# A change to a kernel

A Trainium2 kernel in Tile. Each change is traced through the code before it is run; then its result is given, and at the end why.

## The inputs

From the reference program:

~~~python
D_MODEL = 1024
BATCH = 1
SEQ = 256
DEPTH = 2
CHUNK = 64
HEAD_DIM = 128
MIX_WIDTH = D_MODEL
RET_WIDTH = MIX_WIDTH // 2
SB_WIDTH = MIX_WIDTH - RET_WIDTH
N_RET_HEADS = RET_WIDTH // HEAD_DIM
N_SB_HEADS = SB_WIDTH // HEAD_DIM
D_FF = ((8 * D_MODEL // 3 + 255) // 256) * 256
SB_BLOCK = 128
ROPE_BASE = 10000.0
EPS = 1e-6
IN_WIDTHS = (RET_WIDTH, RET_WIDTH, RET_WIDTH, RET_WIDTH, SB_WIDTH, SB_WIDTH, SB_WIDTH)
IN_WIDTH = sum(IN_WIDTHS)
IN_SPLITS = tuple(int(c) for c in np.cumsum(IN_WIDTHS)[:-1])
GRID_W = 64
CTX_LEN = 256
N_MOD = 9
D_FF_2 = int(math.ceil(8 * D_MODEL / 3 / 128)) * 128
FFN_RES = 0.5
NEG_INF = -1e30
A_WIDTH = D_MODEL // 4
A_HEADS = 4
A_HEAD_DIM = A_WIDTH // A_HEADS
CHUNK_2 = 128
B_WIDTH = D_MODEL // 2
B_HEADS = 4
B_V_DIM = B_WIDTH // B_HEADS
B_QK_DIM = B_V_DIM // 2
C_WIDTH = D_MODEL // 4
C_HEAD_DIM = 64
C_HEADS = C_WIDTH // C_HEAD_DIM
C_KV_HEADS = 2
C_GROUP = C_HEADS // C_KV_HEADS
WINDOW = 128
BLK = 128
W_UV_A = 2 * A_WIDTH
def setup_inputs(seed=0):
    out = dict(first_inputs(seed))
    for name, value in second_inputs(seed + 1).items():
        if name != "x":
            out[name + "_2"] = value
    return out
def setup_inputs(seed=0):
    import zlib
    import numpy as np
    out = dict(_drawn_inputs(seed))
    spreads = {}
    factors = {'ret_norm_g': 5.776,
     'sb_norm_g': 3.325,
     'norm2_g': 3.087,
     'final_g': 2.813,
     'norm_pre_2': 4.546,
     'norm_post_2': 5.186,
     'gmlp_v_gain_2': 25.357,
     'gmlp_b_s_2': 73.425,
     'diff_subln_2': 200.0,
     'swa_sink_2': 8.0}
    for name, (base, spread) in spreads.items():
        noise = np.random.default_rng([zlib.crc32(name.encode()), seed]).standard_normal(out[name].shape)
        drawn = base * np.exp(spread * noise) if base else spread * noise
        out[name] = __import__('jax').numpy.asarray(drawn.astype(out[name].dtype))
    for name, factor in factors.items():
        out[name] = (out[name] * factor).astype(out[name].dtype)
    return out
~~~

## The kernel

This version passes the check below. Parts that the changes do not touch are left out, as marked.

~~~python
import math
from contextlib import ExitStack
import numpy as np
import concourse.bass as bass
import concourse.tile as tile
from concourse import mybir
from concourse._compat import with_exitstack
F32 = mybir.dt.float32
F32R = mybir.dt.float32r
I32 = mybir.dt.int32
AF = mybir.ActivationFunctionType
ALU = mybir.AluOpType
AX = mybir.AxisListType
PSUM = bass.MemoryType.PSUM
P = 128
D = 1024
S = 256
KT = D // P
DEPTH = 2
DFF = 2816
NJ = DFF // P
EPS = 1e-6
NMOD = 9
IN1 = 3584
GC = 256
GW = 1024
R_SLOTS = 5
# ... lines 28 to 42 stand in the diff
C_TRI = 0
C_VALID = 128
C_NEG = 256
# ... lines 46 to 53 left out
TABLES = (("base", N_BASE), ("rope1", N_ROPE1), ("sb1", N_SB1), ("c2", N_C2), ("dec", N_DEC))
def const_tables():
    f = np.float32
    t = {n: np.zeros((P, w), f) for n, w in TABLES}
# ... lines 58 to 64 stand in the diff
    rope1[:64, C_COS1:C_COS1 + S] = rope1[64:, C_COS1:C_COS1 + S] = np.cos(ang)
    rope1[:64, C_SIN1:C_SIN1 + S] = np.sin(ang)
    rope1[64:, C_SIN1:C_SIN1 + S] = -np.sin(ang)
    i = np.arange(P)
# ... lines 69 to 101 left out
        self.start = None
        self.hl = None
class Unit:
# ... lines 105 to 111 stand in the diff
        super().__init__()
        self.name, self.prio = name, prio
    def add(self, pe, fn, grans=(), deps=()):
        u = Unit(pe, fn, tuple(grans), tuple(deps), self)
        for g in u.grans:
            g.left += 1
        self.append(u)
        return u
def plan(streams, r_slots):
    pos = {s: 0 for s in streams}
    t = 0.0
    order, grans = [], []
# ... lines 124 to 127 left out
    while any(pos[s] < len(s) for s in streams):
        best = None
        for s in streams:
# ... lines 131 to 144 left out
            for g in u.grans:
# ... lines 146 to 153 left out
                    n_new += 1
                    start = max(start, rdy)
                else:
# ... lines 157 to 163 stand in the diff
        _, s, u, start = best
        pos[s] += 1
        for g in u.grans:
            if g.idx is None:
                g.idx = len(grans)
# ... lines 169 to 187 left out
def tile_two_blocks(ctx: ExitStack, tc, io, out):
    nc = tc.nc
    V, A, PE, G = nc.vector, nc.scalar, nc.tensor, nc.gpsimd
    ctx.enter_context(tc.manual_schedule())
    cpool = ctx.enter_context(tc.tile_pool(name="cpool", bufs=1))
    raw_p = ctx.enter_context(tc.tile_pool(name="raw_p", bufs=RAW_SLOTS))
    hl_p = ctx.enter_context(tc.tile_pool(name="hl_p", bufs=R_SLOTS))
    wk = ctx.enter_context(tc.tile_pool(name="wk", bufs=1))
    sm = ctx.enter_context(tc.tile_pool(name="sm", bufs=4))
    ps_mm = ctx.enter_context(tc.tile_pool(name="ps_mm", bufs=8, space=PSUM))
# ... lines 198 to 219 stand in the diff
        return wk.tile(shape, F32, tag="t1k", name=name, bufs=4)
    def at_ps(shape, name):
        return ps_mm.tile(shape, F32, tag="mm", name=name)
    def mm_ps(shape, name):
        return ps_mm.tile(shape, F32, tag="mm", name=name)
    def st_ps(name):
        return ps_mm.tile([P, 512], F32, tag="mm", name=name)
    WIDTH = {"m": P, "k": GC, "row": 512}
    def wsl(g, part, k, c0, n):
        w = WIDTH[g.kind]
        return g.hl[:, part, k * w + c0:k * w + c0 + n]
    def mm3(ps, lh, ll, rh, rl, first, last):
        PE.matmul(ps, lh, rh, start=first, stop=False)
        PE.matmul(ps, lh, rl, start=False, stop=False)
        PE.matmul(ps, ll, rh, start=False, stop=last)
# ... lines 235 to 244 left out
    def rsqrt_small(v):
# ... lines 246 to 249 left out
        V.tensor_single_scalar(y.bitcast(I32), v.bitcast(I32), 1, op=ALU.logical_shift_right)
# ... lines 251 to 253 left out
        for _ in range(3):
# ... lines 255 to 263 left out
    def rstd_from(ps, n, inv):
        v = sm.tile([P, 16], F32, tag="rs_v", name="rs_v")[:, :n]
        V.tensor_scalar(v, ps, inv, EPS, op0=ALU.mult, op1=ALU.add)
        return rsqrt_small(v)
    def bcast(rb, y):
# ... lines 269 to 363 stand in the diff
                y = ytile[c]
                ps = mm_ps([P, 2, S], "mm_c")
                proj(ps[:, 0, :], gg[j], y)
                proj(ps[:, 1, :], gu[j], y)
                sg = t1k([P, S], "sg")
                A.activation(sg, ps[:, 0, :], AF.Silu)
                a = t1k([P, S], "a")
                V.tensor_mul(a, sg, ps[:, 1, :])
                if j == 0:
                    abox["t"] = wk.tile([P, 4, 2, S], F32R, tag=f"B{c}", name=f"a{c}")
                hl = abox["t"][:, j % 4]
                A.copy(hl[:, 0, :], a)
# ... lines 376 to 386 stand in the diff
            if j >= 2 and j % 2 == 0:
                row(j // 2 - 1)
        return row(NJ // 2 - 1)
    def load_m(ap, n):
        return [Gran(ap[:, i * P:(i + 1) * P].rearrange("(k p) n -> p k n", p=P), "m") for i in range(n)]
    def load_k(ap, n):
        return [[Gran(ap[512 * e:512 * (e + 1), i * GC:(i + 1) * GC].rearrange("(k p) n -> p k n", p=P), "k")
                 for e in range(2)] for i in range(n)]
    def load_rows(ap, n):
        return [[Gran(ap[i * GC:(i + 1) * GC, 512 * e:512 * (e + 1)].rearrange("(k p) n -> p k n", p=P), "row")
                 for e in range(2)] for i in range(n)]
    def load_mix(ap, n, kcols):
        return [load_k(ap[:, i * GC:(i + 1) * GC], 1)[0] if i in kcols else load_m(ap[:, i * GC:(i + 1) * GC], 2)
                for i in range(n)]
    sx = Stream("x", 2)
# ... lines 402 to 425 stand in the diff
        rows = t2k([P, 4, P], "rows")
        r0, r1, r2, r3 = (rows[:, i, :] for i in range(4))
        def ld(r, at, src, n):
            G.dma_start(r[at:at + n, :], src)
# ... lines 430 to 441 left out
        lp = t2k([P, DEPTH, 4, 64], "lp")
        G.dma_start(lp.rearrange("p l i d -> p (l i d)"),
                    io["diff_lambda_2"].rearrange("l i d -> (l i d)").unsqueeze(0).to_broadcast([P, DEPTH * 256]))
        G.dma_start(sinkt.rearrange("p l h -> p (l h)"),
# ... lines 446 to 453 stand in the diff
        for r, (at, m) in zip(rows, n):
# ... lines 455 to 466 stand in the diff
        sl = sm.tile([P, DEPTH, 2], F32, tag="sl", name="sl", bufs=1)
        V.tensor_reduce(sl, pr, axis=AX.X, op=ALU.add)
        el = sm.tile([P, DEPTH, 2], F32, tag="el", name="el", bufs=1)
        A.activation(el, sl, AF.Exp)
        for l in range(DEPTH):
            li = 0.8 - 0.6 * math.exp(-0.3 * l)
            V.scalar_tensor_tensor(lamt[:, l:l + 1], el[:, l, 0:1], li, el[:, l, 1:2],
# ... lines 474 to 507 stand in the diff
                    post = vecs[:, V_POST + (l * 3 + j) * 8:V_POST + (l * 3 + j) * 8 + 8]
# ... lines 509 to 523 stand in the diff
        V.tensor_sub(o[:, 1, k:k + n, :], src, o[:, 0, k:k + n, :])
    def block1_layer(l, dep):
        gw = load_mix(io["w_in"][l], IN1 // GC, (4, 5, 12, 13))
        B = {}
        def alloc1():
            kq = wk.tile([P, 2, 4, S], F32, tag="k2", name="kq")
            vg = wk.tile([P, 2, 4 * S], F32, tag="v2", name="vg1")
            skq = wk.tile([P, 2, 4, S], F32, tag="A0", name="skq")
            svo = wk.tile([P, 2, 4 * S], F32, tag="A1", name="svo")
            B["rk"], B["rq"], B["sk"], B["sq"] = kq[:, 0], kq[:, 1], skq[:, 0], skq[:, 1]
            B["rv"] = vg[:, 0].rearrange("p (b n) -> p b n", b=2)
# ... lines 535 to 541 stand in the diff
            def fn():
                ps = mm_ps([P, 2, S], "mm_c")
                for m in range(2):
                    proj(ps[:, m, :], gw[gi][m], ytile[X])
# ... lines 546 to 548 left out
                dst = B[name][:, 2 * hb:2 * hb + 2, :]
                t2 = t2k([P, 2, S], "rt")
# ... lines 551 to 557 left out
        def plain(name, gi, scale):
            def fn():
                ps = mm_ps([P, 2, S], "mm_c")
                for m in range(2):
                    proj(ps[:, m, :], gw[gi][m], ytile[X])
                hb = gi % 2
                dst = B[name][:, 2 * hb:2 * hb + 2, :]
                if name == "rg":
                    A.activation(dst, ps, AF.Silu)
                elif scale != 1.0:
                    A.mul(dst, ps, scale)
                else:
                    A.copy(dst, ps)
            return fn
        def tokm(name, gi):
            def fn():
                ps = mm_ps([P, 2, GC], "mm_c")
                proj_t(ps, gw[gi], ytile[X])
                hb = gi % 2
                A.copy(B[name][:, :, hb * GC:(hb + 1) * GC], ps)
            return fn
        order = [(rope("rk", 2), 2, "rk0"), (rope("rq", 0), 0, "rq0"), (tokm("rv", 4), 4, "rv0"),
                 (rope("rk", 3), 3, "rk1"), (rope("rq", 1), 1, "rq1"), (tokm("rv", 5), 5, "rv1"),
                 (plain("sk", 10, 1.0), 10, "sk0"), (plain("sq", 8, 128 ** -0.5), 8, "sq0"),
                 (tokm("sv", 12), 12, "sv0"), (plain("sk", 11, 1.0), 11, "sk1"),
                 (plain("sq", 9, 128 ** -0.5), 9, "sq1"), (tokm("sv", 13), 13, "sv1"),
# ... lines 584 to 589 stand in the diff
            PE.matmul(ps[:, P:S], v[:, 1, h * P:(h + 1) * P], w[:, S:S + P], start=False, stop=True)
        def scores(ps, k, q, h):
            PE.matmul(ps[:, 0:S], k[:, h, 0:P], q[:, h, :], start=True, stop=True)
            PE.matmul(ps[:, S:S + P], k[:, h, P:S], q[:, h, P:S], start=True, stop=True)
# ... lines 594 to 615 left out
        def head_stats(src, name):
            def f():
                ps = st_ps("st_h")
                for h in range(4):
                    for b in range(2):
                        PE.matmul(ps[:, 2 * h + b:2 * h + b + 1], B[src][:, h, b * P:(b + 1) * P], onec[:, 0:1],
                                  start=True, stop=True)
                B[name] = rstd_from(ps[:, :8], 8, 1.0 / P)
            return f
        sbu = []
        for h in range(4):
# ... lines 627 to 633 stand in the diff
                A.activation(e, e, AF.Exp, scale=-1.0)
                A.activation(e, e, AF.Ln, bias=1.0)
                sp = t2k([P, 384], "sp")
# ... lines 637 to 660 left out
        def rapply():
            otile[X] = wk.tile([P, 2, KT, S], F32R, tag="y0", name="o0")
            for hb in range(2):
                rb = st_ps("st_rb")
# ... lines 665 to 673 left out
        def sapply():
            for hb in range(2):
                rb = st_ps("st_rb")
# ... lines 677 to 690 left out
        usa = sat.add(8 * MM4 / 2, sapply, deps=[(us, 1800.0)])
        go = load_rows(io["w_out"][l], 4)
        for i in range(4):
            dep = [(ura, 2500.0)] if i == 0 else ([(usa, 2500.0)] if i == 2 else ())
# ... lines 695 to 724 stand in the diff
        nk = 4 if c == X else 2
        n = nk * P
        n0 = nk - 2
        half = slice(S, 2 * S) if c == X else slice(0, S)
        ev = {}
# ... lines 730 to 748 left out
        def step(name, fn, g, deps=(), after=None):
# ... lines 750 to 766 left out
        def roped(name, gi, dst_of, scale, nop, deps=()):
            box = {}
            def fn():
                if name == "kb0":
                    alloc()
                ps = colps(gi)
                t = dst_of() if c == H else t2k([P, 2, S], "kr")
                if scale == 1.0:
                    A.copy(t, ps)
                else:
                    A.mul(t, ps, scale)
                box["t"] = t
# ... lines 779 to 782 left out
            def fn():
                ps = mm_ps([P, 2, GC], "mm_c")
                proj_t(ps, gw[7 + i], ytile[c])
                A.copy(K2["v"][:, n0:n0 + 2, i * GC:(i + 1) * GC], ps)
# ... lines 787 to 789 left out
            def fn():
                ps = colps(9)
                t = t2k([P, 2, S], "kcr")
                A.copy(t, ps)
                box["t"] = t
            def after():
                t = box["t"]
                ps = at_ps([P, 512], "at_t")
# ... lines 798 to 806 left out
            def fn():
                ps = mm_ps([P, 2, GC], "mm_c")
                proj_t(ps, gw[1], ytile[c])
                vf = B["gv"]
                A.activation(vf, ps, AF.Gelu_apprx_tanh)
                v = vf.rearrange("p b n -> p (b n)").rearrange("p (a d) -> p a d", d=64)
                q = t2k([P, 8, 64], "t2")
                V.tensor_mul(q, v, v)
                ss = sm.tile([P, 8], F32, tag="gss", name="gss", bufs=2)
                V.tensor_reduce(ss, q, axis=AX.X, op=ALU.add)
                r = rstd_from(ss, 8, 1.0 / 64)
                V.tensor_mul(v, v, r.unsqueeze(2).to_broadcast([P, 8, 64]))
                V.tensor_mul(vf, vf, K2["vg"].unsqueeze(1).to_broadcast([P, 2, GC]))
            step("v", fn, gw[1])
        def uvu():
            def fn():
                A.activation(B["gu"], colps(0), AF.Gelu_apprx_tanh)
# ... lines 824 to 832 left out
        if c == H or l == DEPTH - 1:
# ... lines 834 to 851 left out
            late.append(lambda: main.add(4 * MM, wst))
        uvv()
        roped("qb0", 2, lambda: B["q"][:, 0:2, :], 0.125, 1)
        uvu()
# ... lines 856 to 863 stand in the diff
                V.scalar_tensor_tensor(m, extra, -1.0, m, op0=ALU.mult, op1=ALU.min)
            s = sm.tile([P, 1], F32, tag="s", name="s", bufs=8)
            A.activation(p[:, :n], ps[:, :n], AF.Exp, bias=m, accum_out=s)
            if extra is not None:
                e = sm.tile([P, 1], F32, tag="e", name="e", bufs=8)
                A.activation(e, extra, AF.Exp, bias=m)
                return p, (s, e)
            return p, (s, None)
# ... lines 872 to 878 left out
        def transpose_w(w, wt, b):
            ps = at_ps([P, 4, P], "at_t")
            for j in range(nk):
                PE.transpose(ps[:, j, :], w[:, j * P:(j + 1) * P], ident)
            A.copy(wt[:, :nk, b * P:(b + 1) * P], ps[:, :nk, :])
        items = []
# ... lines 885 to 895 stand in the diff
                    V.scalar_tensor_tensor(r1, r1, -1.0, lamt[:, l:l + 1], op0=ALU.mult, op1=ALU.mult)
                    V.tensor_scalar_mul(p1[:, :n], p1[:, :n], r1)
                    V.scalar_tensor_tensor(p0[:, :n], p0[:, :n], r0, p1[:, :n], op0=ALU.mult, op1=ALU.add)
                    B["w"] = B.get("w", []) + [p0]
                def trp(h=h, b=b):
                    if b == 0:
                        B["wt", h] = wk.tile([P, 4, S], F32, tag="wt", name="wt", bufs=2)
# ... lines 903 to 921 left out
        for v in range(2):
            for g in range(2):
                for b in range(2):
                    hh = v * 2 + g
                    def sc(v=v, g=g, b=b, hh=hh):
                        ps = at_ps([P, 512], "at_s")
                        PE.matmul(ps[:, :n], B["qc"][v * 64:v * 64 + 64, g, b * P:(b + 1) * P],
# ... lines 929 to 935 stand in the diff
                        B["w"] = B["w"] + [p]
                    def trp(hh=hh, b=b):
                        if b == 0:
                            B["wtc", hh] = wk.tile([P, 4, S], F32, tag="wt", name="wtc", bufs=2)
# ... lines 940 to 948 left out
                    items.append((MM4 * n / 256, sc, d, (tr, trp), (avc, [], None) if b == 1 else None))
        scu = []
        extra = list(kvdeps)
        def add_sc(i):
# ... lines 953 to 958 stand in the diff
            tv = sat.add(0, items[i][3][0], deps=[(scu[i], 1500.0)])
            if i + DIST < len(items):
                add_sc(i + DIST)
            tu = sat.add(nk * MM, items[i][3][1], deps=[(tv, 1500.0)])
            todo, post = post, []
            for f in todo:
                last = f()
# ... lines 966 to 973 left out
        while post:
            todo, post = post, []
            for f in todo:
                last = f()
        def gm():
# ... lines 979 to 987 left out
            V.tensor_mul(tf, tf, B["gu"])
# ... lines 989 to 993 left out
        def bapply():
            for hb in range(2):
                rb = st_ps("st_rb")
                bcast(rb, B["brs"][:, 4 * hb:4 * hb + 4])
                V.scalar_tensor_tensor(B["bo"][:, 2 * hb:2 * hb + 2, :], B["bo"][:, 2 * hb:2 * hb + 2, :],
                                       subg[:, l:l + 1], rb.rearrange("p (j n) -> p j n", j=2),
                                       op0=ALU.mult, op1=ALU.mult)
# ... lines 1001 to 1007 stand in the diff
              load_rows(io["ffn_w_down_2"][l, 0], 11))
        gw = load_mix(io["w_in_2"][l], 10, (1, 7, 8))
        qcw = io["w_in_2"][l][:, 4 * GC:5 * GC].rearrange("(k p) (v g d) -> p k v g d", p=P, v=2, g=2)
        gw[4] = [Gran([qcw[:, :, v, g, :] for v in range(2)], "m") for g in range(2)]
        go = load_rows(io["w_out_2"][l], 4)
        f1 = (load_m(io["ffn_w_gate_2"][l, 1], NJ), load_m(io["ffn_w_up_2"][l, 1], NJ),
# ... lines 1014 to 1025 stand in the diff
                    continue
            for n_, i in enumerate((0, 3, 1, 2)):
# ... lines 1028 to 1049 stand in the diff
    NP = 2
    PW = GW // NP
    def emit_dma():
        while st["dma"] < len(grans) and st["dma"] - RAW_SLOTS < st["piece"] // NP:
            g = grans[st["dma"]]
            r = raw_p.tile([P, GW], F32, tag="raw", name="raw")
# ... lines 1056 to 1077 left out
    first = True
# ... lines 1079 to 1105 left out
    arrays, io = {}, {}
# ... lines 1107 to 1110 left out
        io[name] = nc.dram_tensor(f"in_{name}_dram", a.shape, _mybir.dt.from_np(a.dtype), kind="ExternalInput").ap()
# ... lines 1112 to 1116 left out
~~~

## The check

Each version is built for the chip and then run in the instruction-level simulator with its race detector on. The run must end, and the outputs must be finite and agree with the reference within bounds. A version can fail by a data race, a semaphore race, a deadlock, NaN or inf, wrong values, a read of memory that it has not written, or a refusal by the build. The simulator fills memory that was never written with NaN and refuses most reads of bytes that still belong to an earlier tile. Tile gives a tile its slot at its first write; tiles of one tag take their slots in the order in which the code first writes them, while other ready work may be reordered; a deadlock over slots is found when the kernel is built.

## Change 1, to the kernel above

~~~diff
--- before.py
+++ after.py
@@ -28,15 +28,13 @@
 RAW_SLOTS = 3
 LOOK = 12000.0
 DIST = 2
-P_BUFS = 5
-MOD_T0 = (15e3, 700e3)
-MOD_DT = (15e3, 16e3)
 MM = 112.0
+MM5 = 215.0
+XMODE = "ps"
 MM4 = 432.0
 C_ID = 0
 C_ONE = 128
-C_SEL = 256
-N_BASE = 258
+N_BASE = 256
 C_COS1 = 0
 C_SIN1 = 256
 N_ROPE1 = 512
@@ -58,7 +56,6 @@
     base, rope1, sb1, c2, dec = (t[n] for n, _ in TABLES)
     base[:, C_ID:C_ID + P] = np.eye(P, dtype=f)
     base[:, C_ONE:C_ONE + P] = 1.0
-    base[0:4, C_SEL:C_SEL + 2] = np.array([[1, 0], [0, 1], [1, 0], [0, 1]], f)
     pos = np.arange(S, dtype=f)
     inv = (f(1.0) / (f(10000.0) ** (np.arange(0, 128, 2, dtype=f) / f(128)))).astype(f)
     ang = (pos[None, :] * inv[:, None]).astype(f)
@@ -105,7 +102,6 @@
     def __init__(self, pe, fn, grans, deps, stream):
         self.pe, self.fn, self.grans, self.deps, self.stream = pe, fn, grans, deps, stream
         self.start = self.end = None
-        self.pace = None
 class Stream(list):
     __hash__ = object.__hash__
     def __init__(self, name, prio):
@@ -157,7 +153,7 @@
                     start = max(start, gready[g.idx])
             if not ok:
                 continue
-            key = (start, -1 if u.pace is not None and t >= u.pace else s.prio)
+            key = (start, s.prio)
             if best is None or key < best[0]:
                 best = (key, s, u, start)
         assert best is not None, [(s.name, pos[s], len(s)) for s in streams]
@@ -198,22 +194,24 @@
     cst = cpool.tile([P, N_BASE], F32, name="cst")
     ident = cst[:, C_ID:C_ID + 128]
     onec = cst[:, C_ONE:C_ONE + 128]
-    res = [wk.tile([P, KT, S], F32, name=f"res{c}") for c in range(2)]
+    dr = ctx.enter_context(tc.tile_pool(name="dr", bufs=1, space=bass.MemoryType.DRAM))
+    res = [wk.tile([P, 2, D], F32, name=f"res{c}") for c in range(2)]
     X, H = 0, 1
     vecs = cpool.tile([P, 320], F32, name="vecs")
     V_N1, V_N2, V_FIN, V_RET, V_SB, V_SUB = 0, 16, 32, 40, 48, 56
     V_C, V_PRE, V_POST, V_BM = 58, 74, 122, 170
-    s4 = cpool.tile([P, KT, 4], F32R, name="s4")
+    sc = cpool.tile([P, 2, KT], F32, name="sc")
     modt = [cpool.tile([P, 72, 2], F32, name=f"modt{l}") for l in range(DEPTH)]
     gain = [[cpool.tile([P, 3, KT], F32, name=f"gain{l}{c}") for c in range(2)] for l in range(DEPTH)]
-    coef = [[cpool.tile([P, 3, KT], F32, name=f"coef{l}{c}") for c in range(2)] for l in range(DEPTH)]
+    coefd = [dr.tile([48, P], F32, name=f"coefd{l}") for l in range(DEPTH)]
     lamt = cpool.tile([P, DEPTH], F32, name="lamt")
     sinkt = cpool.tile([P, DEPTH, 4], F32, name="sinkt")
     subg = cpool.tile([P, DEPTH], F32, name="subg")
     ytile = [None, None]
     otile = [None, None]
     fo = [None, None]
-    acc = [None, None]
+    ssq = [None, None]
+    ctab = [None, None]
     def t2k(shape, name):
         return wk.tile(shape, F32, tag="t2k", name=name, bufs=4)
     def t1k(shape, name):
@@ -269,95 +267,107 @@
         for j in range(y.shape[1]):
             PE.matmul(rb[:, j * P:(j + 1) * P], y[:, j:j + 1].to_broadcast([P, P]), ident,
                       start=True, stop=True)
-    def sq_piece(c, i, src):
-        if i == 0:
-            acc[c] = wk.tile([P, 512], F32, tag=f"acc{c}", name=f"acc{c}")
-            A.activation(acc[c], src, AF.Square)
-            return lambda: None
-        q = t2k([P, 512], "sq")
-        A.activation(q, src, AF.Square)
-        def add():
-            V.tensor_add(acc[c], acc[c], q)
-            if i == 3:
-                V.tensor_add(acc[c][:, :S], acc[c][:, :S], acc[c][:, S:])
-        return add
-    def stat_units(st, c, deps, apply):
+    def sq_piece(c, b, e, src):
+        if b == 0 and e == 0:
+            ssq[c] = sm.tile([P, 2, 2], F32, tag=f"ssq{c}", name="ssq", bufs=2)
+        A.activation(t2k([P, 512], "sq"), src, AF.Square, accum_out=ssq[c][:, b, e:e + 1])
+    def rpiece(c, b, e):
+        return res[c][:, b, e * 512:(e + 1) * 512]
+    def rstd_tok(c):
+        v = sm.tile([P, 16], F32, tag="rs_v", name="rs_v")[:, :2]
+        V.tensor_add(v, ssq[c][:, :, 0], ssq[c][:, :, 1])
+        V.tensor_scalar(v, v, 1.0 / D, EPS, op0=ALU.mult, op1=ALU.add)
+        return rsqrt_small(v)
+    def pre_units(st, c, gain_of, shift_of, deps):
         box = {}
-        def stat():
-            ps = st_ps("st_s")
-            for b in range(2):
-                PE.matmul(ps[:, b:b + 1], acc[c][:, b * P:(b + 1) * P], onec[:, 0:1],
-                          start=True, stop=True)
-            box["y"] = rstd_from(ps[:, 0:2], 2, 1.0 / D)
-        u = st.add(2 * MM4 / 2, stat, deps=deps)
-        def ap():
-            rb = st_ps("st_rb")
-            bcast(rb, box["y"])
-            apply(rb[:, :S])
-        return st.add(MM4, ap, deps=[(u, 1600.0)])
-    def pre_apply(c, gain_of, shift_of):
-        def f(rb):
-            y = wk.tile([P, 2, KT, S], F32R, tag=f"y{c}", name=f"y{c}")
-            ytile[c] = y
-            def low(k, t):
-                if shift_of is None:
-                    V.tensor_sub(y[:, 1, k, :], t, y[:, 0, k, :])
-                else:
-                    V.scalar_tensor_tensor(y[:, 1, k, :], t, shift_of(k), y[:, 0, k, :],
-                                           op0=ALU.add, op1=ALU.subtract)
-            before = None
-            for k in range(KT):
-                t = t1k([P, S], "t")
-                V.scalar_tensor_tensor(t, res[c][:, k, :], gain_of(k), rb, op0=ALU.mult, op1=ALU.mult)
-                if shift_of is None:
-                    A.copy(y[:, 0, k, :], t)
-                else:
-                    A.activation(y[:, 0, k, :], t, AF.Identity, bias=shift_of(k))
-                if before is not None:
-                    low(*before)
-                before = (k, t)
-            low(*before)
-        return f
-    def post_apply(c, coef_of):
-        def f(rb):
-            add = lambda: None
-            for i in range(4):
-                t = t2k([P, 512], "t2")
+        def head():
+            r = rstd_tok(c)
+            z = wk.tile([P, 2, D], F32, tag=f"A{c}", name=f"z{c}")
+            for e in range(2):
+                for b in range(2):
+                    V.tensor_scalar_mul(z[:, b, e * 512:(e + 1) * 512], rpiece(c, b, e), r[:, b:b + 1])
+            box["z"] = z
+        u = st.add(0, head, deps=deps)
+        def tr(i):
+            def fn():
+                if i == 0:
+                    ytile[c] = wk.tile([P, 2, KT, S], F32R, tag=f"y{c}", name=f"y{c}")
+                y, z = ytile[c], box["z"]
+                ps = mm_ps([P, 2, S], "mm_y")
                 for j in range(2):
                     k = 2 * i + j
-                    V.scalar_tensor_tensor(t[:, j * S:(j + 1) * S], fo[c][:, k, :], coef_of(k), rb,
+                    for b in range(2):
+                        PE.transpose(ps[:, j, b * P:(b + 1) * P], z[:, b, k * P:(k + 1) * P], ident)
+                for j in range(2):
+                    k = 2 * i + j
+                    if shift_of is None:
+                        A.activation(y[:, 0, k, :], ps[:, j, :], AF.Copy, scale=gain_of(k))
+                        V.scalar_tensor_tensor(y[:, 1, k, :], ps[:, j, :], gain_of(k), y[:, 0, k, :],
+                                               op0=ALU.mult, op1=ALU.subtract)
+                    else:
+                        A.activation(y[:, 0, k, :], ps[:, j, :], AF.Identity, bias=shift_of(k), scale=gain_of(k))
+                        t = t1k([P, S], "t")
+                        V.scalar_tensor_tensor(t, ps[:, j, :], gain_of(k), y[:, 0, k, :],
+                                               op0=ALU.mult, op1=ALU.subtract)
+                        V.tensor_scalar_add(y[:, 1, k, :], t, shift_of(k))
+            return fn
+        d = [(u, 3000.0)]
+        for i in range(4):
+            u = st.add(4 * MM, tr(i), deps=d)
+            d = ()
+        return u
+    def post_units(st, c, deps):
+        def fn():
+            r = rstd_tok(c)
+            for b in range(2):
+                for e in range(2):
+                    t = t2k([P, 512], "t2")
+                    V.scalar_tensor_tensor(t, fo[c][b][e], r[:, b:b + 1], ctab[c][:, e * 512:(e + 1) * 512],
                                            op0=ALU.mult, op1=ALU.mult)
-                r = res[c][:, 2 * i:2 * i + 2, :].rearrange("p a n -> p (a n)")
-                V.tensor_add(r, r, t)
-                add()
-                add = sq_piece(c, i, r)
-            add()
-        return f
-    def row_units(st, c, gp, src_of, first, last, direct, deps):
-        out_u = []
-        for i in range(4):
-            def fn(i=i):
-                if first and i == 0 and not direct:
-                    fo[c] = wk.tile([P, KT, S], F32, tag=f"A{c}", name=f"fo{c}")
-                ps = mm_ps([P, 2, S], "mm_r")
-                for m in range(2):
-                    for k in range(2):
-                        xh, xl = src_of(k)
-                        c0 = (2 * (i % 2) + m) * P
-                        mm3(ps[:, m, :], wsl(gp[i // 2], 0, k, c0, P), wsl(gp[i // 2], 1, k, c0, P),
-                            xh, xl, k == 0, k == 1)
-                dst = (res[c] if direct else fo[c])[:, 2 * i:2 * i + 2, :]
-                if first and not direct:
-                    A.copy(dst, ps)
+                    V.tensor_add(rpiece(c, b, e), rpiece(c, b, e), t)
+                    sq_piece(c, b, e, rpiece(c, b, e))
+        return st.add(0, fn, deps=deps)
+    def coef_unit(st, l, c, j):
+        def fn():
+            ctab[c] = wk.tile([P, D], F32, tag=f"coef{c}", name=f"coef{c}")
+            r = (c * 3 + j) * 8
+            G.dma_start(ctab[c], coefd[l][r:r + 8, :].rearrange("k p -> (k p)").unsqueeze(0).to_broadcast([P, D]))
+        st.add(0, fn, deps=[(mod_done[l], 3000.0)])
+    def row_units(st, c, gp, src_of, first, last, mode, deps):
+        u = None
+        order = ((0, 0), (0, 1), (1, 0), (1, 1)) if last else ((0, 0), (1, 0), (0, 1), (1, 1))
+        for n_, (b, e) in enumerate(order):
+            def fn(b=b, e=e, n_=n_):
+                if first and n_ == 0:
+                    if mode == "sb":
+                        t = wk.tile([P, 2, D], F32, tag=f"A{c}", name=f"fo{c}")
+                        fo[c] = [[t[:, x, y * 512:(y + 1) * 512] for y in range(2)] for x in range(2)]
+                    else:
+                        fo[c] = [[None, None], [None, None]]
+                if mode == "sb":
+                    ps = mm_ps([P, 512], "mm_r")
                 else:
-                    V.tensor_add(dst, dst, ps)
+                    if first:
+                        fo[c][b][e] = mm_ps([P, 512], "mm_f")
+                    ps = fo[c][b][e]
+                op, cl = (True, True) if mode == "sb" else (first, last)
+                for k in range(2):
+                    xh, xl = (t[:, b * P:(b + 1) * P] for t in src_of(k))
+                    mm3(ps, xh, xl, wsl(gp[e], 0, k, 0, 512), wsl(gp[e], 1, k, 0, 512),
+                        op and k == 0, cl and k == 1)
+                if mode == "sb":
+                    if first:
+                        A.copy(fo[c][b][e], ps)
+                    else:
+                        V.tensor_add(fo[c][b][e], fo[c][b][e], ps)
+                elif mode == "res" and last:
+                    V.tensor_add(rpiece(c, b, e), rpiece(c, b, e), ps)
                 if last:
-                    sq_piece(c, i, dst.rearrange("p a n -> p (a n)"))()
-            out_u.append(st.add(12 * MM, fn, grans=[gp[i // 2]], deps=deps if i == 0 else ()))
-        return out_u[-1]
-    def ffn(st, c, gg, gu, gd, direct, dep):
+                    sq_piece(c, b, e, rpiece(c, b, e) if mode == "res" else fo[c][b][e])
+            u = st.add(6 * MM5, fn, grans=[gp[e]], deps=deps if n_ == 0 else ())
+        return u
+    def ffn(st, c, gg, gu, gd, mode, dep, pace):
         abox = {}
-        last_u = None
         cols = {}
         def col(j):
             def fn():
@@ -376,11 +386,12 @@
                 V.tensor_sub(hl[:, 1, :], a, hl[:, 0, :])
                 abox[j] = hl
             cols[j] = st.add(48 * MM, fn, grans=[gg[j], gu[j]], deps=[dep] if j == 0 else ())
+            pace.append(cols[j])
         def row(s):
             def src(k):
                 t = abox[2 * s + k]
                 return t[:, 0, :], t[:, 1, :]
-            return row_units(st, c, gd[s], src, s == 0, s == NJ // 2 - 1, direct,
+            return row_units(st, c, gd[s], src, s == 0, s == NJ // 2 - 1, mode,
                              [(cols[2 * s + 1], 2200.0)])
         for j in range(NJ):
             col(j)
@@ -402,24 +413,13 @@
     sh = Stream("h", 0)
     sat = Stream("att", 1)
     smod = Stream("mod", 5)
-    def to_feat(c, t):
-        for i in range(4):
-            ps = at_ps([P, 512], "at_t")
-            for j in range(2):
-                for b in range(2):
-                    k = 2 * i + j
-                    PE.transpose(ps[:, j * S + b * P:j * S + (b + 1) * P], t[:, b, k * P:(k + 1) * P], ident)
-            A.copy(res[c][:, 2 * i:2 * i + 2, :].rearrange("p a n -> p (a n)"), ps)
-            if c == X:
-                sq_piece(c, i, res[c][:, 2 * i:2 * i + 2, :].rearrange("p a n -> p (a n)"))()
     tok = {}
     T1 = {}
+    pace0, pace1 = [], []
     def start0():
         nc.sync.dma_start(cst, io["tab_base"])
-        t = wk.tile([P, 2, 2, D], F32, tag="y1", name="tok")
-        for c, src in ((X, io["x"][0]), (H, io["ctx_2"][0])):
-            tok[c] = t[:, c]
-            nc.sync.dma_start(tok[c], src.rearrange("(b p) d -> p b d", p=P))
+        for b in range(2):
+            nc.sync.dma_start(res[X][:, b, :], io["x"][0, b * P:(b + 1) * P, :])
         for n, tag in (("rope1", "kc"), ("sb1", "vc"), ("dec", "B1")):
             T1[n] = wk.tile([P, dict(TABLES)[n]], F32, tag=tag, name="tab_" + n)
             G.dma_start(T1[n], io["tab_" + n])
@@ -446,8 +446,11 @@
                     io["swa_sink_2"].rearrange("l h -> (l h)").unsqueeze(0).to_broadcast([P, DEPTH * 4]))
         tok["rows"] = [r0, r1, r2, r3]
         tok["lp"] = lp
+        nc.sync.dma_start(res[H], io["ctx_2"][0].rearrange("(b p) d -> p b d", p=P))
     def start1():
-        to_feat(X, tok[X])
+        for b in range(2):
+            for e in range(2):
+                sq_piece(X, b, e, rpiece(X, b, e))
         rows = tok["rows"]
         ps = at_ps([P, 512], "at_v")
         n = [(0, 74), (74, 96), (170, 72), (242, 72)]
@@ -455,12 +458,7 @@
             PE.transpose(ps[:, at:at + m], r[:m, :], ident[:m, :m])
         A.copy(vecs[:, :314], ps[:, :314])
     def start2():
-        to_feat(H, tok[H])
-        sc = sm.tile([P, 2, KT], F32, tag="sc", name="sc", bufs=1)
         A.activation(sc.rearrange("p c k -> p (c k)"), vecs[:, V_C:V_C + 16], AF.Silu)
-        for c in range(2):
-            V.tensor_copy(s4[:, :, c], sc[:, c, :])
-            V.tensor_sub(s4[:, :, 2 + c], sc[:, c, :], s4[:, :, c])
         lp = tok["lp"]
         pr = t1k([P, DEPTH, 2, 64], "pr")
         V.tensor_mul(pr, lp[:, :, 0:4:2, :], lp[:, :, 1:4:2, :])
@@ -474,34 +472,56 @@
                                    op0=ALU.add, op1=ALU.subtract)
             V.tensor_scalar_mul(subg[:, l:l + 1], vecs[:, V_SUB + l:V_SUB + l + 1], 1.0 - li)
     sx.add(0, start0)
-    u_s1 = sx.add(20 * MM, start1)
-    u_s2 = sx.add(16 * MM, start2)
-    mod_done = []
-    for l in range(DEPTH):
-        gm = load_k(io["w_mod_2"][l], 36)
-        for i in range(36):
-            mbox = {}
-            def fn(l=l, i=i, g=gm[i], mbox=mbox):
-                ps = mm_ps([P, 512], "mm_m")
-                for k in range(KT):
-                    for part in range(2):
-                        PE.matmul(ps[0:4, :GC], s4[:, k, :], wsl(g[k // 4], part, k % 4, 0, GC),
-                                  start=(k == 0 and part == 0), stop=(k == KT - 1 and part == 1))
-                t = sm.tile([4, GC], F32, tag="mo", name="mo", bufs=2)
-                V.tensor_copy(t, ps[0:4, :GC])
-                mbox["t"] = t
-            u = smod.add(16 * MM, fn, grans=gm[i], deps=[(u_s2 if l == 0 else mod_done[0], 3000.0)])
-            u.pace = MOD_T0[l] + i * MOD_DT[l]
-            def fn2(l=l, i=i, mbox=mbox):
+    u_s1 = sx.add(4 * MM, start1)
+    u_s2 = sx.add(0, start2)
+    totals = {}
+    mod_done = [Unit(0, None, (), (), smod) for _ in range(DEPTH)]
+    def mod_units(l, after, pace):
+        wm = io["w_mod_2"][l]
+        M = {"raw": {}}
+        def load(g):
+            if g >= 72:
+                return
+            i, k = divmod(g, 8)
+            if l == 0:
+                if g == 0:
+                    M["big"] = wk.tile([P, 4, D], F32, tag="y1", name="modbuf")
+                r = M["big"][:, g % 2, :]
+            else:
+                r = wk.tile([P, D], F32, tag="wt", name="modraw", bufs=2)
+            M["raw"][g] = r
+            G.dma_start(r, wm[k * P:(k + 1) * P, i * D:(i + 1) * D])
+        def part(g):
+            i, k = divmod(g, 8)
+            def fn():
+                if g == 0:
+                    load(0)
+                    load(1)
+                if k == 0:
+                    M["acc"] = ([M["big"][:, 2 + c, :] for c in range(2)] if l == 0 else
+                                [wk.tile([P, D], F32, tag="p", name="modacc", bufs=3) for c in range(2)])
+                r = M["raw"].pop(g)
+                for c in range(2):
+                    if k == 0:
+                        V.tensor_scalar_mul(M["acc"][c], r, sc[:, c, k:k + 1])
+                    else:
+                        V.scalar_tensor_tensor(M["acc"][c], r, sc[:, c, k:k + 1], M["acc"][c],
+                                               op0=ALU.mult, op1=ALU.add)
+                load(g + 2)
+            return fn
+        def total(i):
+            def fn():
                 ps = st_ps("st_m")
-                for j in range(2):
-                    PE.matmul(ps[:, 2 * j:2 * j + 2], mbox["t"][:, j * P:(j + 1) * P], cst[0:4, C_SEL:C_SEL + 2],
-                              start=True, stop=True)
-                bm = vecs[:, V_BM + 72 * l + 2 * i:V_BM + 72 * l + 2 * i + 2]
-                V.tensor_add(modt[l][:, 2 * i:2 * i + 2, :], ps[:, :4].rearrange("p (j c) -> p j c", c=2),
-                             bm.unsqueeze(2).to_broadcast([P, 2, 2]))
-            smod.add(2 * 60.0, fn2, deps=[(u, 2500.0)])
-        def fin(l=l):
+                for c in range(2):
+                    for j in range(8):
+                        PE.matmul(ps[:, c * 8 + j:c * 8 + j + 1], M["acc"][c][:, j * P:(j + 1) * P], onec[:, 0:1],
+                                  start=True, stop=True)
+                bm = vecs[:, V_BM + 72 * l + 8 * i:V_BM + 72 * l + 8 * i + 8]
+                V.tensor_add(modt[l][:, 8 * i:8 * i + 8, :].rearrange("p k c -> p c k"),
+                             ps[:, :16].rearrange("p (c k) -> p c k", c=2), bm.unsqueeze(1).to_broadcast([P, 2, 8]))
+            return fn
+        def fin():
+            cf = sm.tile([P, 2, 3, KT], F32, tag="cf", name="cf", bufs=1)
             for c in range(2):
                 for j in range(3):
                     pre = vecs[:, V_PRE + (l * 3 + j) * 8:V_PRE + (l * 3 + j) * 8 + 8]
@@ -509,15 +529,25 @@
                     i1, i2 = (3 * j + 1) * 8, (3 * j + 2) * 8
                     V.scalar_tensor_tensor(gain[l][c][:, j, :], modt[l][:, i1:i1 + 8, c], 1.0, pre,
                                            op0=ALU.add, op1=ALU.mult)
-                    V.scalar_tensor_tensor(coef[l][c][:, j, :], modt[l][:, i2:i2 + 8, c],
+                    V.scalar_tensor_tensor(cf[:, c, j, :], modt[l][:, i2:i2 + 8, c],
                                            0.5 if j != 1 else 1.0, post, op0=ALU.mult, op1=ALU.mult)
-        mod_done.append(smod.add(0, fin))
+            ps = st_ps("st_c")
+            PE.transpose(ps[0:48, :P], cf.rearrange("p c j k -> p (c j k)"), ident)
+            t = t1k([P, S], "cft")
+            A.copy(t[0:48, :P], ps[0:48, :P])
+            G.dma_start(coefd[l], t[0:48, :P])
+        for g in range(72):
+            u = smod.add(0, part(g), deps=[(pace[g * len(pace) // 72], 0.0)] + after)
+            if g % 8 == 7:
+                totals[l, g // 8] = smod.add(8 * MM4, total(g // 8), deps=[(u, 2500.0)])
+        d = mod_done[l]
+        d.fn = fin
+        d.pe = 2 * MM
+        smod.append(d)
     def mgain(l, c, j):
         return lambda k: gain[l][c][:, j, k:k + 1]
     def mshift(l, c, j):
         return lambda k: modt[l][:, 24 * j + k, c:c + 1]
-    def mcoef(l, c, j):
-        return lambda k: coef[l][c][:, j, k:k + 1]
     def split_o(c, k, n, src):
         o = otile[c]
         A.copy(o[:, 0, k:k + n, :], src)
@@ -535,7 +565,7 @@
             B["rg"] = vg[:, 1].rearrange("p (h n) -> p h n", h=4)
             B["sv"] = svo[:, 0].rearrange("p (b n) -> p b n", b=2)
             B["ro"] = B["so"] = svo[:, 1].rearrange("p (h n) -> p h n", h=4)
-        u = stat_units(sx, X, dep, pre_apply(X, lambda k: vecs[:, V_N1 + 8 * l + k:V_N1 + 8 * l + k + 1], None))
+        u = pre_units(sx, X, lambda k: vecs[:, V_N1 + 8 * l + k:V_N1 + 8 * l + k + 1], None, dep)
         first = [(u, 2500.0)]
         ev = {}
         def rope(name, gi):
@@ -584,6 +614,7 @@
                  (plain("rg", 6, 1.0), 6, "rg0"), (plain("rg", 7, 1.0), 7, "rg1")]
         for fn, gi, nm in order:
             ev[nm] = sx.add(48 * MM, fn, grans=gw[gi], deps=first)
+            pace0.append(ev[nm])
             first = ()
         def av(ps, v, h, w):
             PE.matmul(ps[:, :S], v[:, 0, h * P:(h + 1) * P], w[:, 0:S], start=True, stop=False)
@@ -627,7 +658,9 @@
             def s1(h=h):
                 ps = at_ps([P, 512], "at_z")
                 scores(ps, B["sk"], B["sq"], h)
-                z = wk.tile([P, 384], F32, tag="p", name="z", bufs=P_BUFS)
+                if h % 2 == 0:
+                    B["zz"] = wk.tile([P, 2, 384], F32, tag="p", name="z", bufs=3)
+                z = B["zz"][:, h % 2, :]
                 e = t2k([P, 384], "e")
                 A.copy(z, ps[:, :384])
                 A.activation(e, ps[:, :384], AF.Abs)
@@ -695,30 +728,38 @@
             def src(k, i=i):
                 o = otile[X]
                 return o[:, 0, 2 * i + k, :], o[:, 1, 2 * i + k, :]
-            u = row_units(sx, X, go[i], src, i == 0, i == 3, True, dep)
-        u = stat_units(sx, X, [(u, 2200.0)],
-                       pre_apply(X, lambda k: vecs[:, V_N2 + 8 * l + k:V_N2 + 8 * l + k + 1], None))
+            u = row_units(sx, X, go[i], src, i == 0, i == 3, "res", dep)
+        u = pre_units(sx, X, lambda k: vecs[:, V_N2 + 8 * l + k:V_N2 + 8 * l + k + 1], None, [(u, 1000.0)])
+        if l == DEPTH - 1:
+            def fg():
+                ctab[X] = wk.tile([P, D], F32, tag="coef0", name="fing")
+                G.dma_start(ctab[X], io["final_g"].unsqueeze(0).to_broadcast([P, D]))
+            sx.add(0, fg)
         u = ffn(sx, X, load_m(io["w_gate"][l], NJ), load_m(io["w_up"][l], NJ),
-                load_rows(io["w_down"][l], 11), True, (u, 2500.0))
-        return [(u, 2200.0)], usa
-    dep = [(u_s1, 3000.0)]
+                load_rows(io["w_down"][l], 11), "res", (u, 1500.0), pace0)
+        return [(u, 1000.0)], usa
+    dep = [(u_s1, 0.0)]
     for l in range(DEPTH):
         dep, usa1 = block1_layer(l, dep)
-    def fin_apply(rb):
-        for k in range(KT):
-            V.scalar_tensor_tensor(res[X][:, k, :], res[X][:, k, :], vecs[:, V_FIN + k:V_FIN + k + 1], rb,
-                                   op0=ALU.mult, op1=ALU.mult)
-        for i in range(4):
-            sq_piece(X, i, res[X][:, 2 * i:2 * i + 2, :].rearrange("p a n -> p (a n)"))()
-    u_fin = stat_units(sx, X, dep, fin_apply)
+    def fin_norm():
+        r = rstd_tok(X)
+        for b in range(2):
+            for e in range(2):
+                V.scalar_tensor_tensor(rpiece(X, b, e), rpiece(X, b, e), r[:, b:b + 1],
+                                       ctab[X][:, e * 512:(e + 1) * 512], op0=ALU.mult, op1=ALU.mult)
+                sq_piece(X, b, e, rpiece(X, b, e))
+    u_fin = sx.add(0, fin_norm, deps=dep)
+    mod_units(0, [(u_s2, 0.0)], pace0[:62])
     K2 = {}
+    att_first, att_end = {}, {}
     C2 = {}
     def open2():
-        for i in range(4):
-            sq_piece(H, i, res[H][:, 2 * i:2 * i + 2, :].rearrange("p a n -> p (a n)"))()
+        for b in range(2):
+            for e in range(2):
+                sq_piece(H, b, e, rpiece(H, b, e))
         C2["t"] = wk.tile([P, N_C2], F32, tag="c2", name="tab_c2")
         G.dma_start(C2["t"], io["tab_c2"])
-    u_open = sh.add(0, open2, deps=[(usa1, 0.0)])
+    u_open = sh.add(0, open2, deps=[(usa1, 0.0), (mod_done[0], 1000.0)])
     ORDER = [5, 6, 7, 8, 9, 2, 3, 4, 1, 0]
     def attn2(l, c, main, gw, kv_only, dep, kvdeps):
         B = {}
@@ -856,8 +897,9 @@
         roped("qb1", 3, lambda: B["q"][:, 2:4, :], 0.125, 1)
         roped("qc", 4, lambda: B["qc"], 0.125, 1)
         flush()
-        def soft(ps, extra=None):
-            p = wk.tile([P, 512], F32, tag="p", name="p", bufs=P_BUFS)
+        def ptile():
+            return wk.tile([P, 2, 512], F32, tag="p", name="p", bufs=3)
+        def soft(p, ps, extra=None):
             m = sm.tile([P, 1], F32, tag="m", name="m", bufs=8)
             V.tensor_reduce(m, ps[:, :n], axis=AX.X, op=ALU.max, negate=True)
             if extra is not None:
@@ -885,11 +927,12 @@
         for h in range(4):
             for b in range(2):
                 def sc(h=h, b=b):
+                    pt = ptile()
                     for m in range(2):
                         ps = at_ps([P, 512], "at_s")
                         PE.matmul(ps[:, :n], B["q"][m * 64:m * 64 + 64, h, b * P:(b + 1) * P],
                                   K2["k"][m * 64:m * 64 + 64, h, 0:n], start=True, stop=True)
-                        B["p", h, b, m] = soft(ps)
+                        B["p", h, b, m] = soft(pt[:, m, :], ps)
                 def tr(h=h, b=b):
                     (p0, s0), (p1, s1) = B["p", h, b, 0], B["p", h, b, 1]
                     r0, r1 = recip(s0), recip(s1)
@@ -929,7 +972,7 @@
                                   K2["kc"][v * 64:v * 64 + 64, 0:n], start=True, stop=True)
                         if c == X:
                             V.tensor_add(ps[:, S:2 * S], ps[:, S:2 * S], C2["t"][:, C_BAND + b * S:C_BAND + (b + 1) * S])
-                        B["pc", hh, b] = soft(ps, sinkt[:, l, hh:hh + 1])
+                        B["pc", hh, b] = soft(ptile()[:, 0, :], ps, sinkt[:, l, hh:hh + 1])
                     def tr(hh=hh, b=b):
                         p, se = B["pc", hh, b]
                         V.tensor_scalar_mul(p[:, :n], p[:, :n], recip(se))
@@ -953,6 +996,7 @@
             scu.append(sat.add(items[i][0], items[i][1], deps=items[i][2] + extra))
         for i in range(DIST):
             add_sc(i)
+        att_first[l, c] = scu[0]
         post = []
         last = None
         for i in range(len(items)):
@@ -1001,7 +1045,8 @@
                 split_o(c, 2 + 2 * hb, 2, B["bo"][:, 2 * hb:2 * hb + 2, :])
         uba = sat.add(8 * MM4 / 2, bapply, deps=[(ug, 3500.0)])
         return {0: (ug, 2500.0), 3: (ug, 3500.0), 1: (uba, 2500.0), 2: (uba, 2500.0)}, ev
-    cur = {X: [(u_fin, 9000.0)], H: [(u_open, 3500.0)]}
+    cur = {X: [(u_fin, 4500.0)], H: [(u_open, 3000.0)]}
+    hpace = [[], []]
     for l in range(DEPTH):
         last = l == DEPTH - 1
         f0 = (load_m(io["ffn_w_gate_2"][l, 0], NJ), load_m(io["ffn_w_up_2"][l, 0], NJ),
@@ -1014,12 +1059,17 @@
               load_rows(io["ffn_w_down_2"][l, 1], 11))
         hev = None
         for c, main in ((H, sh), (X, sx)):
-            u = stat_units(main, c, cur[c] + [(mod_done[l], 1500.0)], pre_apply(c, mgain(l, c, 0), mshift(l, c, 0)))
-            u = ffn(main, c, *f0, False, (u, 2500.0))
-            u = stat_units(main, c, [(u, 2200.0)], post_apply(c, mcoef(l, c, 0)))
-            u = stat_units(main, c, [(u, 7000.0)], pre_apply(c, mgain(l, c, 1), mshift(l, c, 1)))
+            mode = "sb" if c == H else XMODE
+            junk = []
+            u = pre_units(main, c, mgain(l, c, 0), mshift(l, c, 0), cur[c] + [(mod_done[l], 1500.0)])
+            coef_unit(main, l, c, 0)
+            u = ffn(main, c, *f0, mode, (u, 1500.0), hpace[0] if c == H and l == 0 else junk)
+            u = post_units(main, c, [(u, 1000.0)])
+            u = pre_units(main, c, mgain(l, c, 1), mshift(l, c, 1), [(u, 5500.0)])
             kvdeps = [] if c == H else [(hev[k], 1500.0) for k in ("kb0", "kb1", "kcvc", "vb1")]
-            od, ev = attn2(l, c, main, gw, last and c == H, (u, 2500.0), kvdeps)
+            if not (last and c == H):
+                coef_unit(main, l, c, 1)
+            od, ev = attn2(l, c, main, gw, last and c == H, (u, 1500.0), kvdeps)
             if c == H:
                 hev = ev
                 if last:
@@ -1028,22 +1078,26 @@
                 def src(k, i=i, c=c):
                     o = otile[c]
                     return o[:, 0, 2 * i + k, :], o[:, 1, 2 * i + k, :]
-                u = row_units(main, c, go[i], src, n_ == 0, n_ == 3, False, [od[i]])
-            u = stat_units(main, c, [(u, 2200.0)], post_apply(c, mcoef(l, c, 1)))
-            u = stat_units(main, c, [(u, 7000.0)], pre_apply(c, mgain(l, c, 2), mshift(l, c, 2)))
-            u = ffn(main, c, *f1, False, (u, 2500.0))
-            u = stat_units(main, c, [(u, 2200.0)], post_apply(c, mcoef(l, c, 2)))
-            cur[c] = [(u, 7000.0)]
+                u = row_units(main, c, go[i], src, n_ == 0, n_ == 3, mode, [od[i]])
+            att_end[l, c] = od[1][0]
+            u = post_units(main, c, [(u, 1000.0)])
+            u = pre_units(main, c, mgain(l, c, 2), mshift(l, c, 2), [(u, 5500.0)])
+            coef_unit(main, l, c, 2)
+            u = ffn(main, c, *f1, "ps" if last else mode, (u, 1500.0), hpace[1] if c == H and l == 0 else junk)
+            u = post_units(main, c, [(u, 1000.0)])
+            cur[c] = [(u, 5500.0)]
+        if l == 0:
+            n0 = 32
+            mod_units(1, [(mod_done[0], 0.0)], [hpace[0][g * 21 // n0] for g in range(n0)]
+                      + [hpace[1][g * 21 // (72 - n0)] for g in range(72 - n0)])
+            for u in smod:
+                if any(d in hpace[1] for d, _ in u.deps):
+                    u.deps += ((att_end[0, X], 0.0),)
+            att_first[0, H].deps += ((totals[1, n0 // 8 - 1], 0.0),)
     def finish():
-        o = wk.tile([P, 2, D], F32, tag="k2", name="outt")
         for b in range(2):
-            for i in range(2):
-                ps = at_ps([P, 512], "at_f")
-                for j in range(4):
-                    PE.transpose(ps[:, j * P:(j + 1) * P], res[X][:, 4 * i + j, b * P:(b + 1) * P], ident)
-                A.copy(o[:, b, i * 512:(i + 1) * 512], ps)
-            nc.sync.dma_start(out[0, b * P:(b + 1) * P, :], o[:, b, :])
-    sx.add(16 * MM, finish, deps=cur[X])
+            nc.sync.dma_start(out[0, b * P:(b + 1) * P, :], res[X][:, b, :])
+    sx.add(0, finish, deps=cur[X])
     order, grans = plan([sx, sat, sh, smod], R_SLOTS)
     st = {"dma": 0, "piece": 0}
     raws = {}
~~~

### Trace

1. The hunks, in order.
- Constants: `P_BUFS`, `C_SEL` and pacing go; `N_BASE` becomes 256; `MM5`, `XMODE = "ps"` are added.
- `res` becomes token-major `[P, 2, D]`; `sc` moves to `cpool`; `coefd` is a new DRAM tile `[48, P]`; `ssq`, `ctab` are new.
- `sq_piece`, `rstd_tok`, `pre_units`, `post_units`, `coef_unit`, `row_units`: tags `ssq{c}`, `A{c}`, `y{c}`, `coef{c}`, `mm`.
- `start0/1/2`: direct loads into `res`.
- `mod_units`: VectorE accumulation, tags `y1`, `wt`, `p`; `fin` transposes and stores to `coefd`.
- Tag `p`: `bufs=3`, paired tiles `zz` and `pt`.
- Block 1: mode `"res"`, `fg`, `fin_norm`. Block 2: modes, pacing dependencies, `finish`.

2. Does `ssq` lose statistics? `sq_piece` allocates at `b == 0 and e == 0`. Both orders in `row_units` start with (0,0), and so do all other callers. Each `accum_out` goes to its own column, and `rstd_tok` adds columns 0 and 1 per b. In `post_units` `r` is computed before the new `ssq` tile is made, with `bufs=2`. Whether `accum_out` overwrites its target the Trainium skill does not say; `soft` writes a fresh `s` tile and uses it as a row sum, so it overwrites here.

3. `pre_units`. Each transpose writes fp32 `[128,128]` into `ps[:, j, b*P:(b+1)*P]`; `[P,2,256]` fp32 is 2048 bytes, one bank. The Trainium skill, "PSUM — Partial Sum Buffer", states that several transposes packed in a bank are fine since nothing accumulates. For i=3, k is 6 and 7, `z` columns 768..1023. ScalarE and VectorE both read `ps`; the first VectorE read needs `y[:,0,k]` from ScalarE, and Tile serializes same-bank pairs of engines. Each `scalar_tensor_tensor` has one PSUM input. Low part: ps·gain − hi + shift, correct.
Is `AF.Copy, scale=gain_of(k)` legal with a pointer scale? The Trainium skill, "ScalarE activation tables: per-element evaluation and per-set limits", says Copy gets its own operand handling in the compiler back end, without saying what it excludes. This stays open as a risk; no printed line shows a refusal.

4. Tag `A{c}` has one slot. Block 1: `z0` lives from `head` to `tr(3)`, and `skq` (tag `A0`) is first written by `plain("sk")`, later in `sx`. The next `z0` follows the out-projection, which waits on `usa`, after the readers of `skq`. For H: `z1`, then `fo1`, whose last reader is `post_units`, then `z1` again. The first `z1` follows `u_open`, which depends on `usa1`, the last use of `svo` (tag `A1`). Uses of `A{c}` inside `attn2` are in lines left out.

5. `row_units` operands. `mm3(ps, xh, xl, wh, wl)` gives xh·wh, xh·wl, xl·wh, with `lhsT` `[128 features, 128 tokens]` and `rhs` `wsl(gp[e], part, k, 0, 512)`: kind `"row"`, width 512, k=1 covers 512..1023 of `GW`. Output is 512 fp32, one bank. In `"ps"`/`"res"` mode `start` is set only at `first`, k=0; each (b,e) owns its bank, so no group clears another's bits. Block 1 runs i=0..3 with first=0, last=3; block 2 uses `n_`. In `"res"`, `res += ps` happens once at `last`.

6. Do eight `mm` slots suffice? X holds four `mm_f` banks from row 0 to the last row or to `post_units`. H uses `"sb"` and holds none across units: in the last layer H leaves by `continue` before `f1`, so `"ps" if last` reaches only X. Four banks remain. The score unit `sc` takes two `at_s` tiles, each released by `soft` in the same unit. `total` and `fin` take one each. The next X group allocates after `post_units`, which frees the four.

7. Layer-0 modulation on tag `y1`. `big` is `[P,4,1024]` fp32, 16384 bytes, equal to `y` (2·8·256·4). g=0 loads slices 0 and 1; `part(g)` reads slice g%2, then `load(g+2)` overwrites it, a write-after-read on one tile that Tile tracks. g=70 calls `load(72)`, which returns. `total(i)` stands between `part(8i+7)` and `part(8i+8)`, so it reads the right `M["acc"]`. H's `y1` comes after `mod_done[0]`. The removed `tok` tile was the earlier `y1` user. `sc` is written in `start2`, and `after` holds `u_s2`. Pace index for g=71: 71·62//72 = 61; `pace0` has 2·(14+22) = 72 entries. The inner `def sc` in `attn2` is local to it.

8. Layer-1 modulation shares tags `wt` (2 slots) and `p` (3 slots) with attention. Does it starve them? `part(30)` calls `load(32)` and `part(31)` calls `load(33)`, so two `modraw` tiles take both `wt` slots before `total(3)`. Their readers are `part(32)` and `part(33)`. `len(pace)` is 72, so g=32 is paced by `hpace[1][0]` and gains the dependency on `att_end[0, X]`.

9. Following that: `att_first[0, H]` depends on `totals[1, 3]`, which follows `part(31)` in `smod`. The first `trp` of H then allocates `B["wt", 0]` on tag `wt` and writes it in `transpose_w` with `A.copy`. Both slots hold `modraw` 32 and 33, written earlier. They are released only after `part(32)` and `part(33)` read them. Those read no attention data, only `r`, `sc` and new `modacc` tiles, so reordering alone might seem to free them. But `part(32)` has k=0 and first writes two tiles of tag `p`, and tiles of one tag are first written in code order. Every `p` tile of both layer-0 attentions precedes them: 8+8 per stream.

10. Can those `p` tiles all be written without `wt`? With `DIST = 2`, items 0, 1 take two slots, and item 2 the third after `tr(0)`. `p0` is `pt[:, 0, :]` and stays live until `trp` transposes it. The transposes read `w` into a PSUM tile, which frees `p`, but that PSUM tile is released only by `A.copy(wt..., ps)`, which waits for a `wt` slot. Each `trp` thus pins a bank: at most eight items can be transposed, eleven `p` tiles written, short of 32. ScalarE's in-order queue stalls sooner still under `manual_schedule`. The cycle: `wt` write waits for release of `modraw` 32, which waits for `part(32)`, which waits for its `p` slot turn, which waits for attention, which waits for `wt`.

11. Remaining places. `coefd` row (c·3+j)·8+k matches `cf` order `(c j k)`; the largest r is 40, rows 40..47; the store precedes the load through `mod_done[l]`, on a tracked DRAM tile. `fing` (tag `coef0`) is read in `fin_norm` before X's first `coef_unit`. `cf` has one slot with sequential uses. An SBUF total cannot be formed: `res` is unchanged, `p` grows 10→12 KiB, `coef` adds 8 KiB, `acc` and the like go.

12. Weighing. The slot cycle on `wt` follows from `load(g + 2)` crossing the g=32 boundary and holds on every schedule the dependencies allow; it is found at build. The pointer scale on Copy and the SBUF total could refuse the build earlier, but neither is shown. The forecast is a deadlock.

Verdict before the run: it deadlocks (chance of passing: 10 in 100).

### Result

The version deadlocked.

~~~text
DeadlockException: Deadlock detected!
Tile raw_13190 (needed by I-13191, InstDMACopy from kernel.py::1115) is waiting for a slot of tag 'raw' (without tag= or offset=, a tile's tag is its name) of pool 'raw_p' (bufs=3); all of that tag's slots are held by raw_12446, raw_12453, raw_12510.
Tile coef1_14207 (needed by I-14208, InstDMACopy from kernel.py::334) is waiting for a slot of tag 'coef1' (without tag= or offset=, a tile's tag is its name) of pool 'wk' (bufs=1); all of that tag's slots are held by coef1_11290.
Tile wt_12851 (needed by I-12855, InstTensorCopy from kernel.py::925) is waiting for a slot of tag 'wt' (without tag= or offset=, a tile's tag is its name) of pool 'wk' (bufs=2); all of that tag's slots are held by modraw_12781, modraw_12785.
If the tiles on a line above must be live at the same time, raise bufs= for their tag or give some of them another tag.
  line 1167, in kernel: with _tile.TileContext(nc) as tc:
~~~

## Trying a fix

Steps 8 to 10 found this: wt_12851 waits on tag 'wt', whose two slots modraw_12781 and modraw_12785 hold, prefetched by `load(g + 2)` before the attention gate. The raw and coef1 lines likely follow from it. No prefetch may cross `n0`; `part(n0)` must start both loads.

~~~diff
--- before.py
+++ after.py
@@ -477,5 +477,5 @@
     totals = {}
     mod_done = [Unit(0, None, (), (), smod) for _ in range(DEPTH)]
-    def mod_units(l, after, pace):
+    def mod_units(l, after, pace, starts=(0,)):
         wm = io["w_mod_2"][l]
         M = {"raw": {}}
@@ -495,7 +495,7 @@
             i, k = divmod(g, 8)
             def fn():
-                if g == 0:
-                    load(0)
-                    load(1)
+                if g in starts:
+                    load(g)
+                    load(g + 1)
                 if k == 0:
                     M["acc"] = ([M["big"][:, 2 + c, :] for c in range(2)] if l == 0 else
@@ -508,5 +508,6 @@
                         V.scalar_tensor_tensor(M["acc"][c], r, sc[:, c, k:k + 1], M["acc"][c],
                                                op0=ALU.mult, op1=ALU.add)
-                load(g + 2)
+                if not any(g < s <= g + 2 for s in starts):
+                    load(g + 2)
             return fn
         def total(i):
@@ -1090,5 +1091,5 @@
             n0 = 32
             mod_units(1, [(mod_done[0], 0.0)], [hpace[0][g * 21 // n0] for g in range(n0)]
-                      + [hpace[1][g * 21 // (72 - n0)] for g in range(72 - n0)])
+                      + [hpace[1][g * 21 // (72 - n0)] for g in range(72 - n0)], (0, n0))
             for u in smod:
                 if any(d in hpace[1] for d, _ in u.deps):
~~~

Parts 30 and 31 now load nothing, so both `wt` slots are free once their data is read; part 32, behind `att_end[0, X]`, loads 32 and 33, and every piece is still loaded once. The unit plan is unchanged. The two waits on 'raw' and 'coef1' should vanish with the cycle. Remaining risks are a fault it hid: another slot cycle on `mm` or `A1`, a refusal of the pointer scale with `AF.Copy`, or a value error. Chance of passing: 83 in 100.

The patched version passed the check.

The pass confirms that no prefetch across `n0` is needed, and that the `raw` and `coef1` waits, which the cause called only likely consequences, go with the cycle. The patch cures the fault and gives up only the early loads of pieces 32 and 33. The four hunks ran together, and the patched version was not run on a chip. The hidden faults that the forecast feared did not show in the check.

## Why change 1 failed

The deciding rule is the one given with the check: a tile takes its slot at its first write, and tiles of one tag are first written in code order. A prefetched tile therefore holds its slot through any phase that its reader has to wait for. The kernel before the change put no `modraw` on `wt`, so no weight row could take a slot from attention.

On a chip. The build stops while the instructions are being ordered, so no program exists and nothing reaches a chip.

The trace in hindsight. Steps 8 to 10 decided it. The counts of step 7 hold: block 1 fills `pace0` with 72 entries before `mod_units(0, ...)` is called, and the slice keeps 62, so index 61 stands. Step 9 names `A.copy` in `transpose_w` as the blocked write; the message agrees, since its line 925 is that call (line 883 before the change, shifted by 42). The message names no wait on tag `p`, so the part of the cycle that steps 9 and 10 lead through `p` rests on the trace; what the message shows is that the two `modraw` tiles hold both `wt` slots. The doubts of steps 3 and 11, the pointer scale in `AF.Copy, scale=gain_of(k)` and the SBUF total, are settled for the check: the patched version keeps those lines and passes. Steps 4 and 6 rested partly on left-out lines of `attn2`; the pass shows no fault there.

To carry over. When a stream that prefetches borrows a pool tag from another phase and is paused by a dependency on that phase, check which prefetched tiles are live at the pause. If they leave that phase fewer slots of the tag than it needs live at once, and their readers wait on that phase, the build deadlocks; here they held both slots.
